# A change to a kernel

A Trainium2 kernel in raw Bass. Each change is traced through the code before it is run; then its result is given, and at the end why.

## The inputs

From the reference program:

~~~python
D_MODEL = 2048
BATCH = 1
SEQ = 256
DEPTH = 1
HEAD_DIM = 128
DIL_GROUPS = ((128, 1), (512, 4), (2048, 16))
HEADS_PER_DIL_GROUP = 4
N_HEADS_A = HEADS_PER_DIL_GROUP * len(DIL_GROUPS)
N_HEADS_B = 4
WIDTH_A = N_HEADS_A * HEAD_DIM
WIDTH_B = N_HEADS_B * HEAD_DIM
A_OUT = HEADS_PER_DIL_GROUP * HEAD_DIM
D_IN = 3 * WIDTH_A + 3 * WIDTH_B + 2 * D_MODEL
D_FF = 5632
CONV_WIDTH = 3
PLE_DIM = 256
BLOCK = 128
RMS_EPS = 1e-6
ALIBI_MAX = 8.0
N_Q_HEADS = 16
N_KV_HEADS = 2
HEAD_DIM_2 = 64
Q_PER_KV = N_Q_HEADS // N_KV_HEADS
WINDOW = 128
ATTN_WIDTH = N_Q_HEADS * HEAD_DIM_2
KV_WIDTH = N_KV_HEADS * HEAD_DIM_2
SSM_GROUP = 16
SSM_GROUPS = 32
SSM_WIDTH = SSM_GROUP * SSM_GROUPS
SSM_STATE = 64
DT_MIN = 0.001
DT_MAX = 0.1
IN_COLS = ATTN_WIDTH + 2 * KV_WIDTH + SSM_WIDTH + 2 * D_MODEL
NEG_BIG = -1e30
_drawn_inputs = setup_inputs
def setup_inputs(seed=0):
    out = dict(first_inputs(seed))
    for name, value in second_inputs(seed + 1).items():
        if name != "x":
            out[name + "_2"] = value
    return out
def setup_inputs(seed=0):
    import zlib
    import numpy as np
    out = dict(_drawn_inputs(seed))
    spreads = {}
    factors = {'conv_b': 6.741,
     'attn_norm_g_2': 8.0,
     'b_in_2': 8.0,
     'attn_sinks_2': 8.0,
     'ssm_a_re_2': 64.0,
     'ssm_a_im_2': 64.0,
     'ssm_log_dt_2': 64.0,
     'ssm_b_re_2': 64.0,
     'ssm_b_im_2': 64.0,
     'ssm_c_re_2': 64.0,
     'ssm_c_im_2': 64.0,
     'b_glu_2': 8.0,
     'ffn_norm_g_2': 5.733,
     'conv_b_2': 8.0,
     'final_norm_g_2': 7.775}
    for name, (base, spread) in spreads.items():
        noise = np.random.default_rng([zlib.crc32(name.encode()), seed]).standard_normal(out[name].shape)
        drawn = base * np.exp(spread * noise) if base else spread * noise
        out[name] = __import__('jax').numpy.asarray(drawn.astype(out[name].dtype))
    for name, factor in factors.items():
        out[name] = (out[name] * factor).astype(out[name].dtype)
    return out
~~~

## The kernel

This version passes the check below. Parts that the changes do not touch are left out, as marked.

~~~python
import math
from contextlib import ExitStack
import numpy as np
import concourse.bass as bass
from concourse import mybir
F32 = mybir.dt.float32
F32R = mybir.dt.float32r
I32 = mybir.dt.int32
ALU = mybir.AluOpType
ACT = mybir.ActivationFunctionType
AX = mybir.AxisListType
P = 128
TOK = 256
D = 2048
DT = D // P
FF = 5632
FT = FF // P
EPS = 1e-6
NEG = -1e30
PIECE_KT = 4
GROUP = 256
RING = 4
CROSSED = ((0, 0), (1, 0), (0, 1), (1, 1), (0, 2), (0, 3), (1, 2), (1, 3))
ACROSS = tuple((s, j) for j in range(4) for s in range(2))
DILATIONS = (1, 4, 16)
QA, KA, VA, QB, KB, VB, GATE_A, GATE_B = 0, 12, 24, 36, 40, 44, 48, 64
HEADS_A, HEADS_B = 12, 4
HEADS_2, KV_2, HD_2 = 16, 2, 64
Q2, K2, V2, U2, GATE_AT, GATE_SSM, PROJ2 = 0, 8, 9, 10, 14, 30, 46
STATE_TILES, STATE_BLOCK, STATE_RING, ROT_RING = 16, 4, 4, 3
ORDER_2 = [U2, U2 + 2, K2] + list(range(Q2, K2, 2)) + list(range(GATE_AT, PROJ2, 2))
LEAD = 4
# ... lines 33 to 42 left out
def which(place, count, n):
    return [u for u in range(count) if place(u) == n]
BLK = 384
TAB = {"dist0": (0, BLK), "dist1": (BLK, BLK), "dist2": (2 * BLK, BLK), "penb": (3 * BLK, BLK),
       "distw": (4 * BLK, BLK),
       "tri": (5 * BLK, P), "ident": (5 * BLK + P, P), "ones": (5 * BLK + 2 * P, P)}
TAB_COLS = 5 * BLK + 3 * P
SIN, COS, NEG_SIN = 0, 1, 2
STATE_IM, STATE_RE = 0, 1
# ... lines 52 to 57 left out
    PAR[_name] = (_at, _n)
    _at += _n
PAR_COLS = _at
class Stage:
    def __init__(self, name, slots, bodies, x, x_ready, evac):
        self.name, self.slots, self.bodies = name, slots, bodies
        self.x, self.x_ready, self.evac = x, x_ready, evac
        self.crossed, self.spare, self.late, self.hi_first = (), None, {}, None
        self.written_out = 1
        self.pieces = [-(-kt // PIECE_KT) for _, _, kt, _ in slots]
        self.ppb = sum(self.pieces)
        assert self.ppb % RING == 0
    def walk(self, first):
        crossed = self.crossed if first else ()
        return list(crossed) + [(s, j) for s, n in enumerate(self.pieces) for j in range(n) if (s, j) not in crossed]
    def through(self, i, s):
        if isinstance(i, int) and i == 0:
            return max(n for n, (at, _) in enumerate(self.walk(True)) if at == s) + 1
        return i * self.ppb + sum(self.pieces[:s + 1])
def place(stages):
    piece = group = 0
    done = {"act": 0, "dve": 0}
    owner, before, last = [], [], {}
    for st in stages:
        st.piece0, st.group0, st.evac0 = piece, group, done[st.evac]
        n = st.bodies * len(st.slots)
        for g in range(n):
            done[st.evac] += 1
            owner.append((st.evac, done[st.evac]))
            at = ("spare", id(st.spare), g) if st.spare and g < 2 else ("bank", (group + g) % 2)
            before.append(last.get(at))
            last[at] = group + g
        piece += st.bodies * st.ppb
        group += n
    for st in stages:
        st.owner, st.before = owner, before
    return piece, group
def build(nc, a, out):
    with ExitStack() as ctx:
        def sb(name, shape, dt=F32, scope=ctx):
            return scope.enter_context(nc.sbuf_tensor(name, shape, dt))
        def sem(name):
            return ctx.enter_context(nc.semaphore(name))
# ... lines 101 to 127 left out
        def table(name):
            at, n = TAB[name]
            return tab[:, at:at + n]
        def param(name, j):
            return par[:, PAR[name][0] + j:PAR[name][0] + j + 1]
        def param_at(name, j):
            return par[:, bass.ds(PAR[name][0] + j, 1)]
        ident, ones, tri = table("ident"), table("ones"), table("tri")
        def over(kept, *buffers):
            with ExitStack() as scope:
                if kept:
                    sb(f"skip{len(names)}", [P, kept], scope=scope)
                names.append(kept)
                return [sb(*b, scope=scope) for b in buffers]
        names = []
        T = TOK
# ... lines 144 to 155 left out
        f_hi, f_lo, gate_y, gate_g, val_y = over(
            0, ("f_hi", [P, FT, T], F32R), ("f_lo", [P, FT, T], F32R), ("gate_y", [P, 2, T]), ("gate_g", [P, 2, T]),
            ("val_y", [P, 2, T]))
        p_hi, p_lo = over(2 * FT * T, ("p_hi", [P, 2, T], F32R), ("p_lo", [P, 2, T], F32R))
# ... lines 160 to 170 left out
        rot_dram = nc.dram_tensor("rot_kept", (STATE_TILES, P, 3 * TOK), F32, kind="Internal").ap()
        b_dram = nc.dram_tensor("b_kept", (STATE_TILES, 96, TOK), F32, kind="Internal").ap()
        c_dram = nc.dram_tensor("c_kept", (P, STATE_TILES * 64), F32, kind="Internal").ap()
        bank = [ctx.enter_context(nc.psum_tensor(f"bank{i}", [P, 512], F32)) for i in range(2)]
        ps_a = [ctx.enter_context(nc.psum_tensor(f"ps_a{i}", [P, 512], F32)) for i in range(2)]
        ps_t = [ctx.enter_context(nc.psum_tensor(f"ps_t{i}", [P, 512], F32)) for i in range(2)]
        ps_o = ctx.enter_context(nc.psum_tensor("ps_o", [P, 512], F32))
        ps_n = ctx.enter_context(nc.psum_tensor("ps_n", [P, 512], F32))
# ... lines 179 to 185 left out
        evacuated = {"act": sem("evac_act"), "dve": sem("evac_dve")}
        x_hi_ready = sem("x_hi_ready")
        split_ready = sem("split_ready")
        f_ready = sem("f_ready")
# ... lines 190 to 195 left out
        gate_act = sem("gate_act")
# ... lines 197 to 219 left out
        stored = sem("stored")
        def cols(w, kt, x0, step, at=0):
            return (a[w], lambda i: i * (step // G * P) + at // G * P, kt, x0)
        def main_x(first):
            return lambda j: (split_ready, first + j + 1)
        act_x, f_x, p_x = (act_hi, act_lo), (f_hi, f_lo), (p_hi, p_lo)
        G = GROUP
        SPLIT = {}
        at = 0
        for name, n in (("mix", 4), ("y1", 2), ("merged", 4), ("ffn", 4), ("ple_in", 1), ("ple_gate", 4),
                        ("mix2", 4), ("ssm_y", 1), ("attn2", 2), ("ssm", 1), ("merged2", 4), ("ffn2", 4)):
            SPLIT[name] = at
            at += n
        tiles = lambda w, ts: [cols(w, 16, 0, 0, t * P) for t in ts]
        branch1 = [s for k in range(2) for s in
                   (cols("w_branch_a", 4, 0, 2 * G, k * G), cols("w_branch_b", 4, 4, 2 * G, k * G))]
        branch2 = [s for k in range(4) for s in
                   (cols("w_branch_attn_2", 8, 0, 4 * G, k * G), cols("w_branch_ssm_2", 4, 12, 4 * G, k * G))]
        pair = lambda w: [cols(w, 16, 0, 2 * G), cols(w, 16, 0, 2 * G, G)]
        quad = lambda w, kt: [cols(w, kt, 0, 4 * G, k * G) for k in range(4)]
        st_in = Stage("in", pair("w_in"), QB // 4, act_x, main_x(SPLIT["mix"]), "dve")
        st_mix = Stage("mix", tiles("w_in", range(QB, QB + 36, 2)), 1, act_x, None, "dve")
        st_rest = Stage("rest", [cols("w_in", 16, 0, 2 * G, (QB + 36) * P), cols("w_in", 16, 0, 2 * G, (QB + 38) * P)],
                        2, act_x, None, "dve")
        st_branch = Stage("branch", branch1, 4, (y_hi, y_lo), lambda j: (split_ready, SPLIT["y1"] + 2), "dve")
        st_out = Stage("out", pair("w_out"), 4, act_x, main_x(SPLIT["merged"]), "act")
        st_up = Stage("up", [cols("w_up", 16, 0, G), cols("w_up", 16, 0, G, FF)], 22, act_x,
                      main_x(SPLIT["ffn"]), "dve")
        st_down = Stage("down", quad("w_down", FT), 2, f_x, lambda j: (f_ready, 2 * j + 2), "act")
        st_ple = Stage("ple", quad("w_ple_in", 2), 2, p_x, main_x(SPLIT["ple_in"]), "act")
        st_gate = Stage("ple_gate", pair("w_ple_gate"), 4, act_x, main_x(SPLIT["ple_gate"]), "act")
        st_in2 = Stage("in2", tiles("w_in_2", ORDER_2[:20]), 1, act_x, main_x(SPLIT["mix2"]), "dve")
        st_in2b = Stage("in2b", tiles("w_in_2", ORDER_2[20:21]), 1, act_x, None, "dve")
        st_glu = Stage("glu", [cols("w_glu_2", 4, 8, 0, k * G) for k in range(4)], 1, (x2_hi, x2_lo),
                       lambda j: (split_ready, SPLIT["ssm_y"] + 1), "act")
        st_in2c = Stage("in2c", tiles("w_in_2", ORDER_2[21:]), 1, act_x, None, "dve")
        st_branch2 = Stage("branch2", branch2, 2, (x2_hi, x2_lo), lambda j: (split_ready, SPLIT["ssm"] + 1), "dve")
        st_out2 = Stage("out2", pair("w_out_2"), 4, act_x, main_x(SPLIT["merged2"]), "dve")
        st_up2 = Stage("up2", [cols("w_up_2", 16, 0, G, FF), cols("w_up_2", 16, 0, G)], 22, act_x,
                       main_x(SPLIT["ffn2"]), "dve")
        st_down2 = Stage("down2", quad("w_down_2", FT), 2, f_x, lambda j: (f_ready, 22 + 2 * j + 2), "dve")
        stages = [st_in, st_mix, st_rest, st_branch, st_out, st_up, st_down, st_ple, st_gate,
                  st_in2, st_in2b, st_glu, st_in2c, st_branch2, st_out2, st_up2, st_down2]
        for st in (st_up, st_gate, st_up2):
            st.crossed = CROSSED
        st_in.crossed, st_in.spare, st_in.written_out, st_in.hi_first = ACROSS, ps_a, 2, 0
        st_in.late = {11: [(0, 0)], 12: [(0, 1)], 15: [(1, 0)]}
        st_up.crossed, st_up.spare, st_up.written_out, st_up.hi_first = ACROSS, ps_a, 2, 8
        st_up.late = {13: [(0, 0)], 14: [(0, 1)], 15: [(1, 0)]}
        st_down.written_out = 2
        st_ple.written_out, st_ple.late = 2, {g + 3: [(g // 4, g % 4)] for g in range(5)}
        st_gate.crossed, st_gate.hi_first = ACROSS, 16
        st_in2.crossed, st_in2.spare, st_in2.hi_first = ACROSS, ps_t, 24
        place(stages)
        def bodies(eng, st, body):
            for i in range(st.written_out):
                body(i, i == 0)
            if st.bodies > st.written_out:
                with eng.Fori(st.written_out, st.bodies) as i:
                    body(i, False)
        def bank_of(st, i, s):
            if st.spare and isinstance(i, int) and i == 0 and s < 2:
                return st.spare[s]
            return bank[(st.group0 + s) % 2]
        def with_epilogue(eng, st, piece, epilogue, beside=None, carried=None, carry_at=None, ahead=0, late=None):
            n = len(st.slots)
            def body(i, first):
                for at, (s, j) in enumerate(st.walk(first)):
                    if not (first and at < ahead):
                        piece(i, at, s)
                    if isinstance(i, int) and beside:
                        beside(i * st.ppb + at)
                    if first and carried and at == (min(3, st.pieces[0] - 1) if carry_at is None else carry_at):
                        carried()
                    if isinstance(i, int) and (late or st.late):
                        for e in (late or st.late).get(i * st.ppb + at, ()) if epilogue else ():
                            epilogue(*e)
                    elif j == min(3, st.pieces[s] - 1) and epilogue and not (first and s == 0):
                        epilogue(i if s else i - 1, (s - 1) % n)
            bodies(eng, st, body)
            return (lambda: epilogue(st.bodies - 1, n - 1)) if epilogue else None
        def stack_u(eng, m):
            k, rows = m % STATE_RING, slice(32 * (m % STATE_BLOCK), 32 * (m % STATE_BLOCK) + 32)
            at = m // STATE_BLOCK % 2
            for j, half in enumerate((u_hi, u_lo, u_hi)):
                eng.dma_start(u_stack[32 * j:32 * j + 32, k, :].bitcast(F32), half[rows, at, :].bitcast(F32)).then_inc(u_landed[k], 16)
        block = ctx.enter_context(nc.Block())
        @block.sync
        def _(sp):
            sp.dma_start(par[:, 0:DT], a["params"][:, 0:DT]).then_inc(first_landed, 16)
            for st in stages:
# ... lines 311 to 341 left out
                def matrices(n):
                    for c in which(lambda c: at_chunk(c) - 3, 4, n):
                        sp.wait_ge(piece_used, st_down.piece0)
                        if c:
                            sp.wait_ge(b_split, c)
                        sp.dma_start(b_raw[0:96, :, :], a["bc_pad"][0:96, 4 * c:4 * c + 4, 0:TOK]).then_inc(b_raw_landed, 16)
                    if n == 20:
                        sp.dma_start(c_raw[:, :, :], a["bc_pad"][:, :, TOK:]).then_inc(c_raw_landed, 16)
                def body(i, first, st=st):
                    at_row = [col(i) if isinstance(i, int) else sp.snap(col(i)) for _, col, _, _ in st.slots]
                    for at, (s, j) in enumerate(st.walk(first)):
# ... lines 353 to 373 left out
                        if st is st_in and first and at == 5:
                            sp.dma_start(tab[:, :], a["tables"]).then_inc(tab_landed, 16)
                        if st is st_mix and at == 0:
                            sp.dma_start(pT[:, :, :], a["pT"]).then_inc(p_landed, 16)
                bodies(sp, st, body)
            for c in range(4):
                sp.wait_ge(split_ready, at + c + 1)
# ... lines 381 to 383 left out
        def _(pe):
            def mm(o, l, r, start, stop):
                return pe.matmul(o, l, r, start=start, stop=stop, skip_group_check=True)
            def stream(st, beside=None):
                xh, xl = st.x
                def body(i, first):
                    for at, (s, j) in enumerate(st.walk(first)):
                        _, _, kt, x0 = st.slots[s]
                        ps = bank_of(st, i, s)
                        if j == 0 and isinstance(i, int):
                            before = st.before[st.group0 + i * len(st.slots) + s]
                            if before is not None:
                                eng, n = st.owner[before]
                                pe.wait_ge(evacuated[eng], n)
                        elif j == 0:
                            pe.wait_ge(evacuated[st.evac], st.evac0 + i * len(st.slots) + s - 1)
                        q = st.piece0 + i * st.ppb + at
                        k = at % RING
                        n = min(PIECE_KT, kt - j * PIECE_KT)
                        if first and s == 0 and st.hi_first is not None:
                            pe.wait_ge(hi_ready, q + 1)
                            for t in range(n):
                                if t % 2 == 0:
                                    pe.wait_ge(x_hi_ready, st.hi_first + 2 * j + t // 2 + 1)
                                for c in range(2):
                                    mm(ps[:, c * TOK:(c + 1) * TOK], w_hi[:, k, t, c * P:(c + 1) * P],
                                       xh[:, x0 + j * PIECE_KT + t, :], j == 0 and t == 0 and c == 0, False)
                            pe.wait_ge(lo_ready, q + 1)
                            for t in range(n):
                                for c in range(2):
                                    mm(ps[:, c * TOK:(c + 1) * TOK], w_lo[:, k, t, c * P:(c + 1) * P],
                                       xh[:, x0 + j * PIECE_KT + t, :], False, False)
                            pe.wait_ge(*st.x_ready(j))
                            for t in range(n):
                                for c in range(2):
                                    last = mm(ps[:, c * TOK:(c + 1) * TOK], w_hi[:, k, t, c * P:(c + 1) * P],
                                              xl[:, x0 + j * PIECE_KT + t, :], False, j == st.pieces[s] - 1 and t == n - 1)
                            last.then_inc(piece_used, 1)
                            if beside:
                                beside(at)
                            continue
                        if first and s == 0 and st.x_ready:
                            pe.wait_ge(*st.x_ready(j))
                        pe.wait_ge(hi_ready, q + 1)
                        for t in range(n):
                            x = x0 + j * PIECE_KT + t
                            for c in range(2):
                                o = ps[:, c * TOK:(c + 1) * TOK]
                                w = w_hi[:, k, t, c * P:(c + 1) * P]
                                mm(o, w, xh[:, x, :], j == 0 and t == 0 and c == 0, False)
                                mm(o, w, xl[:, x, :], False, False)
                        pe.wait_ge(lo_ready, q + 1)
                        for t in range(n):
                            x = x0 + j * PIECE_KT + t
                            for c in range(2):
                                last = mm(ps[:, c * TOK:(c + 1) * TOK], w_lo[:, k, t, c * P:(c + 1) * P],
                                          xh[:, x, :], False, j == st.pieces[s] - 1 and t == n - 1)
                        last.then_inc(piece_used, 1)
                        if isinstance(i, int) and beside:
                            beside(i * st.ppb + at)
                bodies(pe, st, body)
# ... lines 445 to 458 left out
            def sums_beside(n):
                return lambda piece: sum_squares(n) if piece == {0: 7, 2: 9, 5: 3}[n] else None
            def turn_values(n):
                tile = (VA + 2 * n) if n < HEADS_A // 2 else VB + 2 * n - HEADS_A
                if n >= 2:
                    pe.wait_ge(v_kept, n - 1)
                for t in range(4):
                    last = pe.transpose(ps_t[n % 2][:, t * P:(t + 1) * P],
                                        proj1[:, tile + t // 2, (t % 2) * P:(t % 2) * P + P], ident)
                last.then_inc(v_turned, 1)
            def mixer_1(n):
                if n == 4:
                    pe.wait_ge(evacuated["dve"], st_mix.evac0)
                if n in (4, 5, 6):
                    turn_values(2 * n - 8)
# ... lines 474 to 515 left out
                for h in which(at_stick, HEADS_B, n):
# ... lines 517 to 519 left out
                    mm(ps_a[0][:, 0:TOK], k[:, 0:P], q, True, True)
                    mm(ps_a[0][:, TOK:BLK], k[:, P:TOK], q[:, P:TOK], False, True).then_inc(zb_ready, 1)
                for h in which(lambda h: at_stick(h) + 4, HEADS_B, n):
                    pe.wait_ge(sp_ready, h + 1)
# ... lines 524 to 526 left out
                    mm(ps_t[0][:, P:TOK], ones, sp_b[:, TOK:BLK], False, True)
                    mm(ps_t[0][:, TOK:BLK], tri, sp_b[:, TOK:BLK], False, True).then_inc(cum_ready, 1)
            def mixer_2(n):
                if n == 3:
                    sum_squares(4)
                for m in which(at_input, STATE_TILES, n):
# ... lines 533 to 538 left out
                    mm(ps_a[m % 2][:, 0:TOK], b_rows[0:96, ring, 0:P], u, True, True)
                    mm(ps_a[m % 2][:, TOK:], b_rows[0:96, ring, P:], u, False, True).then_inc(v_ready, 1)
                for m in which(lambda m: at_state(m) + 6, STATE_TILES, n):
                    k = m % STATE_BLOCK
# ... lines 543 to 554 left out
                for h in which(at_head, HEADS_2, n):
# ... lines 556 to 562 left out
                    mm(ps_t[0][:, 0:P], q[:, 0:P], k[:, 0:P], True, True)
                    mm(ps_t[0][:, P:BLK], q[:, P:TOK], k, False, True).then_inc(sc_ready, 1)
                for h in which(lambda h: at_head(h) + 5, HEADS_2, n):
                    pe.wait_ge(p_norm, 8 + h + 1)
# ... lines 567 to 604 left out
        def _(act):
            def hi(st):
                def piece(i, j, s):
                    q = st.piece0 + i * st.ppb + j
                    k = j % RING
                    n = min(PIECE_KT, st.slots[s][2])
                    act.wait_ge(raw_landed[k], 16 * (st.piece0 // RING + j // RING + 1) + i * (16 * st.ppb // RING))
                    if not (isinstance(i, int) and q < RING):
                        act.wait_ge(piece_used, q - RING + 1)
                    act.activation(w_hi[:, k, 0:n, :], w_raw[:, k, 0:n, :], ACT.Copy).then_inc(hi_ready, 1)
                return piece
            def ahead(st, pieces):
                for at in pieces:
                    hi(st)(0, at, st.walk(True)[at][0])
            def stream(st, epilogue=None, beside=None, carried=None, carry_at=None, ahead=0, late=None):
                return with_epilogue(act, st, hi(st), epilogue, beside, carried, carry_at, ahead, late)
            def whole(st, i, s):
                act.wait_ge(piece_used, st.piece0 + st.through(i, s))
            def square(n, j, k, src):
                if not (n == 0 and isinstance(j, int) and j < 2):
                    act.wait_ge(sq_used, 8 * pooled(n) + j - 1)
                act.activation(sq_slot(n, k), src, ACT.Square).then_inc(sq_ready, 1)
            def copy_to(st, dst, norm=None):
                def ep(i, s):
                    whole(st, i, s)
                    pair = i * len(st.slots) + s
                    ps = bank_of(st, i, s)[:, :].rearrange("p (c t) -> p c t", c=2)
                    if norm is not None:
                        square(norm, pair, s % 2, ps)
                    act.activation(dst[:, bass.ds(2 * pair, 2), :], ps, ACT.Copy).then_inc(evacuated["act"], 1)
                return ep
            def square_residual(st, n, done, done0):
                def ep(i, s):
                    pair = i * len(st.slots) + s
                    act.wait_ge(done, done0 + pair + 1)
                    square(n, pair, s % 2, hT[:, bass.ds(2 * pair, 2), :])
                return ep
            def root(n):
                act.wait_ge(sum_ready, n + 1)
                act.activation(rstd[:, :], ps_n[:, 0:TOK], ACT.Sqrt, bias=eps[:, 0:1],
                               scale=1.0 / D).then_inc(std_ready, 1)
# ... lines 646 to 667 left out
            def norm_beside(n):
                def beside(piece):
                    if piece < 4:
                        round_up(n, piece)
                    if n == 2 and piece < 4 or n == 0 and 4 <= piece < 8:
                        for j in (2 * (piece % 4), 2 * (piece % 4) + 1):
                            square(n, j, j % 2, hT[:, 2 * j:2 * j + 2, :])
                    if piece == (7 if n else 11):
                        root(n)
                return beside
            def open_gates(st):
                def ep(i, s):
                    n = (st.group0 - st_mix.group0) + i * len(st.slots) + s
                    if st is st_mix and s < 6:
                        return
                    act.wait_ge(evacuated["dve"], st_mix.evac0 + n + 1)
                    x = proj1[:, bass.ds(QB + 2 * n, 2), :]
                    act.activation(x, x, ACT.Tanh, scale=0.5).then_inc(gates_open, 1)
                return ep
            def add_bias(st):
                def ep(i, s):
                    tile = ORDER_2[{st_in2: 0, st_in2b: 20, st_in2c: 21}[st] + s]
                    gate = tile >= GATE_AT
                    act.wait_ge(evacuated["dve"], st.evac0 + s + 1)
                    for c in range(2):
                        x = proj2[:, tile + c, :]
                        if gate:
                            last = act.activation(x, x, ACT.Tanh, scale=0.5, bias=half_bias(tile + c - GATE_AT))
                        else:
                            last = act.activation(x, x, ACT.Identity, bias=param("b_in_2", tile + c))
                    last.then_inc(biased_ready, 1)
                return ep
            def mixer_1(n):
# ... lines 701 to 717 left out
                for u in which(lambda u: at_unit(u) + LEAD + 5, 8, n):
                    k = 3 * P * (u % 2 + 1)
                    act.wait_ge(p_turned, u + 1)
                    if k > 512:
                        act.activation(pT_buf[:, 512:k], ps_t[1][:, 0:k - 512], ACT.Copy)
                    act.activation(pT_buf[:, 0:min(k, 512)], ps_t[0][:, 0:min(k, 512)], ACT.Copy).then_inc(pt_kept, 1)
                for u in which(lambda u: at_unit(u) + LEAD + 7, 8, n):
                    act.wait_ge(o_ready, u + 1)
# ... lines 726 to 738 left out
            def mixer_2(n, last_ple):
# ... lines 740 to 768 left out
                for h in which(lambda h: at_head(h) + LEAD + 6, HEADS_2, n):
                    act.wait_ge(p_turned, 8 + h + 1)
                    act.activation(pT2_buf, ps_t[1][:, 0:BLK], ACT.Copy).then_inc(pt_kept, 1)
                for h in which(lambda h: at_head(h) + LEAD + 3, HEADS_2, n):
                    b, o = s2_buf[:, h % 2, :], 16 * (h % 2)
                    act.wait_ge(recip_ready, 8 + h + 1)
                    act.activation(b[:, 0:P], b[:, 0:P], ACT.Copy, scale=small2[:, o + 10:o + 11])
                    act.activation(b[:, P:BLK], b[:, P:BLK], ACT.Copy, scale=small2[:, o + 11:o + 12]).then_inc(p_norm, 1)
                for h in which(lambda h: at_head(h) + LEAD + 8, HEADS_2, n):
                    if h % 2:
                        act.wait_ge(o_ready, 8 + h // 2 + 1)
                        act.activation(proj2[:, Q2 + h // 2, :], ps_n[:, 0:TOK], ACT.Copy).then_inc(o_kept, 1)
            def gelu_gate(st, base, func):
                def ep(i, s):
                    if s == 0:
                        return
                    act.wait_ge(evacuated["dve"], st.evac0 + 2 * i + 1)
                    if not (isinstance(i, int) and base + i == 0):
                        act.wait_ge(f_ready, base + i)
                    act.activation(gate_g[:, :, :], gate_y[:, :, :], func).then_inc(gate_act, 1)
                return ep
            act.dma_start(hT[:, 0:4, :], a["xT"][:, 0:4, :]).then_inc(x_landed[0], 16)
            act.preload_act_table(ACT.Sqrt)
            act.wait_ge(consts, 1)
            stream(st_in, None, norm_beside(0))
            act.wait_ge(par_landed, 16)
# ... lines 795 to 798 left out
            act.preload_act_table(ACT.Sqrt)
            ahead(st_up, range(3))
            last()
            root(1)
            ahead(st_up, (3,))
            round_up(2, 0)
            round_up(2, 1)
            def beside_up(piece):
                if piece in (5, 7):
                    round_up(2, (piece - 1) // 2)
                if piece in (7, 8):
                    for c in (2 * piece - 14, 2 * piece - 13):
                        x = slice(4 * c, 4 * c + 4)
                        act.activation(eT[:, x, :], hT[:, x, :], ACT.Square).then_inc(quarter_squared, 1)
                if piece == 13:
                    root(2)
# ... lines 815 to 846 left out
            def ple(i, s):
                whole(st_gate, i, s)
                n = i * 2 + s
                if not (isinstance(i, int) and n == 0):
                    act.wait_ge(ple_used, n)
                act.activation(sg[:, :, :], bank_of(st_gate, i, s)[:, :].rearrange("p (c t) -> p c t", c=2),
                               ACT.Sigmoid).then_inc(evacuated["act"], 1)
                if s or not isinstance(i, int) or i:
                    square(4, n - 1, (s - 1) % 2, hT[:, bass.ds(2 * n - 2, 2), :])
# ... lines 856 to 859 left out
            def last_bias():
                bias(0, 18)
                bias(0, 19)
# ... lines 863 to 866 left out
            def glu(i, s):
                whole(st_glu, i, s)
                dst, func = (glu_v, ACT.Identity) if s < 2 else (glu_g, ACT.Sigmoid)
                for c in range(2):
                    last = act.activation(dst[:, 2 * (s % 2) + c, :],
                                          bank_of(st_glu, i, s)[:, c * TOK:(c + 1) * TOK],
                                          func, bias=param("b_glu_2", 2 * s + c))
                last.then_inc(evacuated["act"], 1)
            last = stream(st_glu, glu, None, last, 2)
            last = stream(st_in2c, add_bias(st_in2c), None, last, 0)
# ... lines 877 to 884 left out
        def _(dve):
            def lo(st):
                def piece(i, j, s):
                    q = st.piece0 + i * st.ppb + j
                    k = j % RING
                    n = min(PIECE_KT, st.slots[s][2])
                    dve.wait_ge(hi_ready, q + 1)
                    dve.tensor_tensor(w_lo[:, k, 0:n, :], w_raw[:, k, 0:n, :], w_hi[:, k, 0:n, :].bitcast(F32),
                                      ALU.subtract).then_inc(lo_ready, 1)
                return piece
            def ahead(st, pieces):
                for at in pieces:
                    lo(st)(0, at, st.walk(True)[at][0])
            def stream(st, epilogue=None, beside=None, carried=None, carry_at=None, ahead=0):
                return with_epilogue(dve, st, lo(st), epilogue, beside, carried, carry_at, ahead)
            def whole(st, i, s):
                dve.wait_ge(piece_used, st.piece0 + st.through(i, s))
            def split(src, hi, lo):
                dve.tensor_copy(hi, src)
                dve.drain()
                return dve.tensor_tensor(lo, src, hi.bitcast(F32), ALU.subtract)
            def root(n):
                dve.wait_ge(std_ready, n + 1)
                dve.reciprocal(rstd[:, :], rstd[:, :])
                dve.drain()
            over_tokens = rstd[:, :].unsqueeze(1).to_broadcast([P, 2, TOK])
            def round_off(n, c):
                dve.wait_ge(x_hi_ready, {0: 0, 2: 8, 3: 16, 4: 24, 5: 32}[n] + 2 * c + 2)
                gain = {0: "g_mix_pre", 2: "g_ffn_pre", 3: None, 4: "attn_norm_g_2", 5: "ffn_norm_g_2"}[n]
                if gain is None:
                    x = slice(4 * c, 4 * c + 4)
                    dve.tensor_tensor(act_lo[:, x, :], hT[:, x, :], act_hi[:, x, :].bitcast(F32),
                                      ALU.subtract).then_inc(split_ready, 1)
                    return
                for t in range(4 * c, 4 * c + 4):
                    last = dve.scalar_tensor_tensor(out=act_lo[:, t, :], in0=hT[:, t, :], scalar=param(gain, t),
                                                    in1=act_hi[:, t, :].bitcast(F32), op0=ALU.mult, op1=ALU.subtract)
                last.then_inc(split_ready, 1)
            def round_off_beside(n, ahead=None):
                def beside(piece):
                    if piece < 3:
                        if ahead and piece < 2:
                            ahead(piece + 2)
                        round_off(n, piece + 1)
                    if piece == 7 and n != 3:
                        root(n)
                return beside
            def normed(src, n, c, parts=1):
                k = 4 // parts
                over = rstd[:, :].unsqueeze(1).to_broadcast([P, k, TOK])
                for at in range(0, 4, k):
                    x, t = slice(4 * c + at, 4 * c + at + k), tmp[:, c % 2, at:at + k, :]
                    dve.wait_ge(gained, 8 * n + 2 * c + (at + k) // 2)
                    dve.tensor_tensor(t, src[:, x, :], over, ALU.mult)
                    dve.drain()
                    dve.tensor_tensor(hT[:, x, :], hT[:, x, :], t, ALU.add).then_inc(resid_ready, k // 2)
            def scaled_to(st, dst, pair0=0):
                def ep(i, s):
                    whole(st, i, s)
                    t = (pair0 + i * len(st.slots) + s) * 2
                    dve.tensor_tensor(dst[:, bass.ds(t, 2), :],
                                      bank_of(st, i, s)[:, :].rearrange("p (c t) -> p c t", c=2),
                                      over_tokens, ALU.mult).then_inc(evacuated["dve"], 1)
                return ep
            def mixer_1(n):
# ... lines 950 to 983 left out
                for h in which(lambda h: at_stick(h) + LEAD + 4, HEADS_B, n):
                    dve.wait_ge(cum_ready, h + 1)
                    dve.tensor_tensor(lw_b[:, :], z_b[:, :], ps_t[0][:, 0:BLK], ALU.subtract).then_inc(lw_ready, 1)
            MAG, ZR, ZI, NZR, NZI, POW = 1, 5, 6, 7, 8, 14
            def discretize(part):
# ... lines 989 to 992 left out
                def ts(o, x, s1, s2, op0, op1=None):
                    dve.tensor_scalar(o, x, s1, s2, op0, op1) if op1 is not None else dve.tensor_scalar(o, x, s1, None, op0)
                    dve.drain()
                def tt(o, x, y, op):
                    dve.tensor_tensor(o, x, y, op)
                    dve.drain()
                def stt(o, x, s, y, op0, op1):
                    dve.scalar_tensor_tensor(out=o, in0=x, scalar=s, in1=y, op0=op0, op1=op1)
                    dve.drain()
# ... lines 1002 to 1111 left out
            def mixer_2(n):
# ... lines 1113 to 1141 left out
                if n == at_head(0) - 1:
                    dve.wait_ge(v_turned, 9)
                    dve.tensor_copy(vtok, ps_t[0][:, 0:TOK].rearrange("p (k c) -> p k c", k=2)).then_inc(pad_ready, 1)
                if n == at_head(0) + 1:
                    dve.drain()
# ... lines 1147 to 1200 left out
            def gated_sum(st, proj, gate0, gate1, open_gate, opened):
                n_pair = len(st.slots) // 2
                def ep(i, s):
                    whole(st, i, s)
                    if s == 0 and isinstance(i, int) and i == 0:
                        dve.wait_ge(open_gate, opened)
                    t = (i * n_pair + s // 2) * 2
                    ps = bank_of(st, i, s)[:, :].rearrange("p (c t) -> p c t", c=2)
                    g0, g1 = proj[:, bass.ds(gate0 + t, 2), :], proj[:, bass.ds(gate1 + t, 2), :]
                    g = g1 if s % 2 else g0
                    dve.scalar_tensor_tensor(out=g, in0=g, scalar=1.0, in1=ps, op0=ALU.add, op1=ALU.mult
                                             ).then_inc(evacuated["dve"], 1)
                    if s % 2:
                        dve.drain()
                        dve.tensor_tensor(g0, g0, g1, ALU.add)
                        dve.drain()
                        hi, lo = act_hi[:, bass.ds(t, 2), :], act_lo[:, bass.ds(t, 2), :]
                        dve.tensor_scalar(hi, g0, 0.5, None, ALU.mult)
                        dve.drain()
                        last = dve.scalar_tensor_tensor(out=lo, in0=g0, scalar=0.5, in1=hi.bitcast(F32),
                                                        op0=ALU.mult, op1=ALU.subtract)
                        if s % 4 == 3:
                            last.then_inc(split_ready, 1)
                return ep
            def conv(dst, ps, w, b, tile, half_tiles):
                for c in range(2):
                    x, y = ps[:, c * TOK:(c + 1) * TOK], dst[:, c, :]
                    dve.tensor_scalar(y, x, param_at(w, 2 * half_tiles + tile + c), param_at(b, tile + c), ALU.mult, ALU.add)
                for back in (1, 2):
                    dve.drain()
                    for c in range(2):
                        x, y = ps[:, c * TOK:(c + 1) * TOK - back], dst[:, c, back:]
                        last = dve.scalar_tensor_tensor(out=y, in0=x, scalar=param_at(w, (2 - back) * half_tiles + tile + c),
                                                        in1=y, op0=ALU.mult, op1=ALU.add)
                return last
            def scaled_pairs(st, at):
                def ep(i, s):
                    whole(st, i, s)
                    t = ORDER_2[at + s]
                    dve.tensor_tensor(proj2[:, t:t + 2, :], bank_of(st, i, s)[:, :].rearrange("p (c t) -> p c t", c=2),
                                      over_tokens, ALU.mult).then_inc(evacuated["dve"], 1)
                return ep
            def ffn(st, base, w, b, tiles, value_conv):
                def ep(i, s):
                    whole(st, i, s)
                    ps = bank_of(st, i, s)
                    pair = ps[:, :].rearrange("p (c t) -> p c t", c=2)
                    if s == 0 or value_conv:
                        dve.tensor_tensor(pair, pair, over_tokens, ALU.mult)
                        dve.drain()
                    if s == 0:
                        conv(gate_y, ps, w, b, 2 * i, tiles).then_inc(evacuated["dve"], 1)
                        return
                    if value_conv:
                        conv(val_y, ps, w, b, 2 * i + FT, tiles).then_inc(evacuated["dve"], 1)
                        dve.drain()
                        dve.wait_ge(gate_act, base + i + 1)
                        dve.tensor_tensor(val_y[:, :, :], val_y[:, :, :], gate_g[:, :, :], ALU.mult)
                    else:
                        dve.tensor_tensor(val_y[:, :, :], pair, over_tokens, ALU.mult).then_inc(evacuated["dve"], 1)
                        dve.drain()
                        dve.wait_ge(gate_act, base + i + 1)
                        dve.tensor_tensor(val_y[:, :, :], val_y[:, :, :], gate_g[:, :, :], ALU.mult)
                    dve.drain()
                    split(val_y[:, :, :], f_hi[:, bass.ds(2 * i, 2), :], f_lo[:, bass.ds(2 * i, 2), :]).then_inc(f_ready, 1)
                return ep
            def add_to_residual(st):
                def ep(i, s):
                    whole(st, i, s)
                    h = hT[:, bass.ds((i * len(st.slots) + s) * 2, 2), :]
                    dve.tensor_tensor(h, h, bank_of(st, i, s)[:, :].rearrange("p (c t) -> p c t", c=2),
                                      ALU.add).then_inc(evacuated["dve"], 1)
                return ep
            def ple(i, s):
                n = i * 2 + s
                dve.wait_ge(evacuated["act"], st_gate.evac0 + n + 1)
                h = hT[:, bass.ds(2 * n, 2), :]
                dve.tensor_tensor(sg[:, :, :], sg[:, :, :], eT[:, bass.ds(2 * n, 2), :], ALU.mult)
                dve.drain()
                dve.tensor_tensor(h, h, sg[:, :, :], ALU.add).then_inc(ple_used, 1)
# ... lines 1281 to 1285 left out
            def beside_in(piece):
                if 1 <= piece < 4:
                    round_off(0, piece)
                if piece == 11:
                    root(0)
# ... lines 1291 to 1311 left out
            def beside_up(piece):
# ... lines 1313 to 1323 left out
                    dve.drain()
                if piece == 9:
                    dve.tensor_tensor(eT[:, 0:4, :], eT[:, 0:4, :], eT[:, 8:12, :], ALU.add)
                    dve.drain()
                    dve.tensor_tensor(eT[:, 0:2, :], eT[:, 0:2, :], eT[:, 2:4, :], ALU.add).then_inc(quarters_added, 1)
                if piece == 13:
                    root(2)
            last = stream(st_up, ffn(st_up, 0, "conv_w", "conv_b", 2 * FT, True), beside_up, ahead=4)
            def beside_down(n):
                if n == 4:
                    dve.wait_ge(p_landed, 16)
                    dve.drain()
                    split(pT[:, :, :], p_hi[:, :, :], p_lo[:, :, :]).then_inc(split_ready, 1)
                if n in (5, 11, 15, 22):
                    discretize((5, 11, 15, 22).index(n))
                for c in which(lambda c: at_chunk(c) + 1, 4, n):
                    dve.wait_ge(b_rounded, c + 1)
                    dve.tensor_tensor(b_new[64:96, :, :], b_raw[64:96, :, :], b_new[64:96, :, :].bitcast(F32),
                                      ALU.subtract).then_inc(b_split, 1)
                if n in (25, 26, 28):
                    output_matrices((25, 26, 28).index(n))
                if n in (35, 39):
                    turn_tables((n - 35) // 4)
            last = stream(st_down, None, beside_down, last)
            def fed(c):
                normed(m2T, 1, c)
            def beside_ple(piece):
                if piece == 4:
                    root(3)
                if piece == 6:
                    fed(0)
# ... lines 1355 to 1359 left out
            def beside_gate(piece):
                if piece == 0:
                    fed(1)
                if piece == 1:
                    round_off(3, 1)
                if piece == 2:
                    fed(2)
                if piece == 3:
                    round_off(3, 2)
                    fed(3)
                if piece == 5:
                    round_off(3, 3)
# ... lines 1372 to 1376 left out
            def beside_glu(piece):
                if piece in (1, 3):
                    c = piece // 2
                    if c == 0:
                        dve.wait_ge(o_kept, 16)
                    split(proj2[:, Q2 + 4 * c:Q2 + 4 * c + 4, :], x2_hi[:, 4 * c:4 * c + 4, :],
                          x2_lo[:, 4 * c:4 * c + 4, :]).then_inc(split_ready, 1)
            stream(st_glu, None, beside_glu, last)
            def gate_glu(piece):
                if piece == 2:
                    dve.wait_ge(evacuated["act"], st_glu.evac0 + 4)
                    dve.tensor_tensor(glu_v[:, :, :], glu_v[:, :, :], glu_g[:, :, :], ALU.mult)
                    dve.drain()
                    split(glu_v[:, :, :], x2_hi[:, 12:16, :], x2_lo[:, 12:16, :]).then_inc(split_ready, 1)
# ... lines 1391 to 1393 left out
            def up_beside(piece):
                if piece < 4:
                    round_off(5, piece)
                if piece == 2:
                    last_out()
                    dve.drain()
                if piece == 7:
                    root(5)
# ... lines 1402 to 1412 left out
        def _(pool):
# ... lines 1414 to 1444 left out
            def imaginary(n):
                pool.wait_ge(scans_ready, n + 1)
                pool.drain()
                pool.tensor_tensor(turn_t[:, :, :], scn[:, :, :], rot[:, n % ROT_RING, COS:NEG_SIN + 1, :], ALU.mult)
                pool.drain()
                if n >= 2:
                    pool.wait_ge(x_used, n - 1)
                pool.tensor_tensor(xs[:, n % 2, 1, :], turn_t[:, STATE_IM, :], turn_t[:, STATE_RE, :], ALU.subtract).then_inc(x_im_ready, 1)
            def add_gained(n, src, gain, st, beside=None):
                def scale(j):
                    pool.wait_ge(evacuated["act"], st.evac0 + j + 1)
                    for t in (2 * j, 2 * j + 1):
                        last = pool.tensor_scalar(src[:, t, :], src[:, t, :], param(gain, t), None, ALU.mult)
                    last.then_inc(gained, 1)
                    if beside:
                        beside(j)
                add_squares(n, scale)
            add_squares(0)
            add_gained(1, mT, "g_mix_post", st_out)
            def turned(j):
                first, end = {2: (0, 5), 3: (5, 10), 4: (10, 16)}.get(j, (0, 0))
                for n in range(first, end):
                    rotations(n)
# ... lines 1468 to 1478 left out
    def put(name, v):
        at, n = TAB[name]
        t[:, at:at + n] = v
# ... lines 1482 to 1493 left out
    def put(name, x, rows=1):
        at, n = PAR[name]
        t[:, at:at + n] = np.asarray(x).reshape(rows * n // rows, P).T
# ... lines 1497 to 1505 left out
def padded(v):
    bc = np.zeros((P, STATE_TILES, 2 * P + 64), np.float32)
    for i, part in enumerate(("re", "im")):
        vb, vc = np.asarray(v[f"ssm_b_{part}_2"])[0], np.asarray(v[f"ssm_c_{part}_2"])[0]
        for g in range(32):
            ch, st = 16 * (g % 2), 64 * (g % 2)
            for j in range(3):
                bc[32 * j + ch:32 * j + ch + 16, g // 2, i * P + st:i * P + st + 64] = vb[g].T
            bc[st:st + 64, g // 2, 2 * P + 32 * i + ch:2 * P + 32 * i + ch + 16] = vc[g].T
    return bc
def grouped(w):
    rows, n = w.shape
    return np.ascontiguousarray(w.reshape(rows // P, P, n // GROUP, GROUP).transpose(2, 1, 0, 3)).reshape(
        n // GROUP * P, rows // P * GROUP)
WEIGHTS = ["w_in", "w_branch_a", "w_branch_b", "w_out", "w_up", "w_down", "w_ple_in", "w_ple_gate",
           "w_in_2", "w_glu_2", "w_branch_attn_2", "w_branch_ssm_2", "w_out_2", "w_up_2", "w_down_2"]
def kernel(**inputs):
    import concourse.bacc as bacc
    from concourse.bass_utils import run_bass_kernel_spmd
    def turned(x, tiles):
        return np.ascontiguousarray(np.asarray(x).reshape(TOK, tiles, P).transpose(2, 1, 0))
# ... lines 1527 to 1531 left out
    a = {k: nc.dram_tensor(f"in_{k}", v.shape, mybir.dt.from_np(v.dtype), kind="ExternalInput").ap()
         for k, v in arrays.items()}
    out = nc.dram_tensor("out_T", (P, DT, TOK), F32, kind="ExternalOutput").ap()
# ... lines 1535 to 1539 left out
~~~

## The check

Each version is built for the chip and then run in the instruction-level simulator with its race detector on. The run must end, and the outputs must be finite and agree with the reference within bounds. A version can fail by a data race, a semaphore race, a deadlock, NaN or inf, wrong values, a read of memory that it has not written, or a refusal by the build. The simulator fills memory that was never written with NaN and refuses most reads of bytes that still belong to an earlier tile.

## Change 1, to the kernel above

~~~diff
--- before.py
+++ after.py
@@ -64,6 +64,7 @@
         self.x, self.x_ready, self.evac = x, x_ready, evac
         self.crossed, self.spare, self.late, self.hi_first = (), None, {}, None
         self.written_out = 1
+        self.banks, self.lag = None, 1
         self.pieces = [-(-kt // PIECE_KT) for _, _, kt, _ in slots]
         self.ppb = sum(self.pieces)
         assert self.ppb % RING == 0
@@ -84,7 +85,8 @@
         for g in range(n):
             done[st.evac] += 1
             owner.append((st.evac, done[st.evac]))
-            at = ("spare", id(st.spare), g) if st.spare and g < 2 else ("bank", (group + g) % 2)
+            at = (("spare", id(st.spare), g) if st.spare and g < 2 else ("bank", (group + g) % 2) if st.banks is None
+                  else st.banks[g % len(st.banks)])
             before.append(last.get(at))
             last[at] = group + g
         piece += st.bodies * st.ppb
@@ -243,8 +245,9 @@
                         2, act_x, None, "dve")
         st_branch = Stage("branch", branch1, 4, (y_hi, y_lo), lambda j: (split_ready, SPLIT["y1"] + 2), "dve")
         st_out = Stage("out", pair("w_out"), 4, act_x, main_x(SPLIT["merged"]), "act")
-        st_up = Stage("up", [cols("w_up", 16, 0, G), cols("w_up", 16, 0, G, FF)], 22, act_x,
+        st_up = Stage("up", [cols("w_up", 16, 0, 2 * G, at) for at in (0, FF, G, FF + G)], 11, act_x,
                       main_x(SPLIT["ffn"]), "dve")
+        st_up.banks, st_up.lag = (("bank", 0), ("bank", 1), ("turn", 0), ("turn", 1)), 2
         st_down = Stage("down", quad("w_down", FT), 2, f_x, lambda j: (f_ready, 2 * j + 2), "act")
         st_ple = Stage("ple", quad("w_ple_in", 2), 2, p_x, main_x(SPLIT["ple_in"]), "act")
         st_gate = Stage("ple_gate", pair("w_ple_gate"), 4, act_x, main_x(SPLIT["ple_gate"]), "act")
@@ -264,8 +267,8 @@
             st.crossed = CROSSED
         st_in.crossed, st_in.spare, st_in.written_out, st_in.hi_first = ACROSS, ps_a, 2, 0
         st_in.late = {11: [(0, 0)], 12: [(0, 1)], 15: [(1, 0)]}
-        st_up.crossed, st_up.spare, st_up.written_out, st_up.hi_first = ACROSS, ps_a, 2, 8
-        st_up.late = {13: [(0, 0)], 14: [(0, 1)], 15: [(1, 0)]}
+        st_up.crossed, st_up.spare, st_up.hi_first = ACROSS, ps_a, 8
+        st_up.late = {13: [(0, 0)], 15: [(0, 1)]}
         st_down.written_out = 2
         st_ple.written_out, st_ple.late = 2, {g + 3: [(g // 4, g % 4)] for g in range(5)}
         st_gate.crossed, st_gate.hi_first = ACROSS, 16
@@ -280,6 +283,9 @@
         def bank_of(st, i, s):
             if st.spare and isinstance(i, int) and i == 0 and s < 2:
                 return st.spare[s]
+            if st.banks is not None:
+                kind, n = st.banks[s % len(st.banks)]
+                return (bank if kind == "bank" else ps_t)[n]
             return bank[(st.group0 + s) % 2]
         def with_epilogue(eng, st, piece, epilogue, beside=None, carried=None, carry_at=None, ahead=0, late=None):
             n = len(st.slots)
@@ -289,14 +295,19 @@
                         piece(i, at, s)
                     if isinstance(i, int) and beside:
                         beside(i * st.ppb + at)
-                    if first and carried and at == (min(3, st.pieces[0] - 1) if carry_at is None else carry_at):
-                        carried()
+                    if first and carried:
+                        at0 = min(3, st.pieces[0] - 1) if carry_at is None else carry_at
+                        for n_carried, one_carried in enumerate(carried if isinstance(carried, tuple) else (carried,)):
+                            if at == at0 + 3 * n_carried:
+                                one_carried()
                     if isinstance(i, int) and (late or st.late):
                         for e in (late or st.late).get(i * st.ppb + at, ()) if epilogue else ():
                             epilogue(*e)
-                    elif j == min(3, st.pieces[s] - 1) and epilogue and not (first and s == 0):
-                        epilogue(i if s else i - 1, (s - 1) % n)
+                    elif j == min(3, st.pieces[s] - 1) and epilogue and not (first and s < st.lag):
+                        epilogue(i if s >= st.lag else i - 1, (s - st.lag) % n)
             bodies(eng, st, body)
+            if epilogue and st.lag == 2:
+                return (lambda: epilogue(st.bodies - 1, n - 2)), (lambda: epilogue(st.bodies - 1, n - 1))
             return (lambda: epilogue(st.bodies - 1, n - 1)) if epilogue else None
         def stack_u(eng, m):
             k, rows = m % STATE_RING, slice(32 * (m % STATE_BLOCK), 32 * (m % STATE_BLOCK) + 32)
@@ -396,7 +407,8 @@
                                 eng, n = st.owner[before]
                                 pe.wait_ge(evacuated[eng], n)
                         elif j == 0:
-                            pe.wait_ge(evacuated[st.evac], st.evac0 + i * len(st.slots) + s - 1)
+                            behind = 2 if st.banks is None else len(st.banks)
+                            pe.wait_ge(evacuated[st.evac], st.evac0 + i * len(st.slots) + s + 1 - behind)
                         q = st.piece0 + i * st.ppb + at
                         k = at % RING
                         n = min(PIECE_KT, kt - j * PIECE_KT)
@@ -780,8 +792,9 @@
                         act.activation(proj2[:, Q2 + h // 2, :], ps_n[:, 0:TOK], ACT.Copy).then_inc(o_kept, 1)
             def gelu_gate(st, base, func):
                 def ep(i, s):
-                    if s == 0:
+                    if s % 2 == 0:
                         return
+                    i = i * (len(st.slots) // 2) + s // 2
                     act.wait_ge(evacuated["dve"], st.evac0 + 2 * i + 1)
                     if not (isinstance(i, int) and base + i == 0):
                         act.wait_ge(f_ready, base + i)
@@ -1244,6 +1257,7 @@
                 def ep(i, s):
                     whole(st, i, s)
                     ps = bank_of(st, i, s)
+                    i, s = i * (len(st.slots) // 2) + s // 2, s % 2
                     pair = ps[:, :].rearrange("p (c t) -> p c t", c=2)
                     if s == 0 or value_conv:
                         dve.tensor_tensor(pair, pair, over_tokens, ALU.mult)
~~~

### Trace

1. Hunks in order.
- `Stage` gains `banks` and `lag`.
- `place` keys a group by `st.banks[g % len(st.banks)]` when banks are set.
- `st_up` goes from 2 slots by 22 bodies to 4 slots by 11, on bank[0], bank[1], ps_t[0], ps_t[1], with lag 2.
- `written_out` of `st_up` falls to 1, and `late` becomes `{13: [(0, 0)], 15: [(0, 1)]}`.
- `bank_of` maps "turn" to `ps_t`.
- `with_epilogue` accepts a tuple of carried epilogues, 3 pieces apart, delays epilogues by `lag`, and returns two closures for lag 2.
- The loop wait of PE on `evacuated` uses `behind`.
- `gelu_gate` and `ffn` renumber (i, s) to pair and half. They touch gate_y, gate_g, val_y, f_hi, f_lo, `gate_act`, `f_ready`.

2. Weight columns. FF // G = 22 and the step is 2G. Body i gives row groups 2i, 2i+22, 2i+1, 2i+23 for slots 0 to 3. Body 10 gives 20, 42, 21, 43, the last of 44. Pair number i*2 + s//2 runs 0 to 21, and `bass.ds(2 * i, 2)` ends at tile 43. The comprehension's `at` is local to it, so the outer SPLIT total that `split_ready, at + c + 1` uses is unchanged. Indices agree.

3. PSUM. Body 0 uses ps_a[0], ps_a[1], ps_t[0], ps_t[1]. Are the earlier mixer reads of ps_t done? No `before` exists for ("turn", n). PE reaches st_up only after `x_hi_ready`, which comes from normed data after branch and out. The printed readers are `pT_buf` copies (`pt_kept`) and `lw_b` (`lw_ready`), engine-ordered well before that. Body 1 slot 0 waits evac0+4+0+1-4 = evac0+1 for bank[0], whose last user was st_out. ACT ran `last()` before `round_up(2, 0)`, so that read is behind `x_hi_ready`. ScalarE is strict FIFO. Body 2 slot 0 waits evac0+5, group 4, which is exactly the previous bank[0] user. Body 1 slot 2 waits evac0+3, group 2 in ps_t[0]. Body 10 slot 3 waits evac0+40, group 39. The recurrence holds.

4. Epilogue order. `walk(True)` places slots 0 and 1 at 0..7, slot 2 at 8..11, slot 3 at 12..15. Late runs (0,0) at 13 and (0,1) at 15. In body 1 the j==3 points give (0,2), (0,3), (1,0), (1,1) at pieces 19, 23, 27, 31. `whole` for (0,2) through a register is 0*16+12 = 12, and for (1,0) it is 16+4 = 20. Body 10 ends with (10,1), leaving (10,2) and (10,3). Each runs once, in order.

5. Deadlock in the stream? PE at piece 24 needs evac0+3, which DVE gives at 19. At piece 28 it needs evac0+4, given at 23. DVE's (0,3) at 23 waits `gate_act` 2, which ACT issues at its own 23 after hi(23), needing only piece 19 used. No cycle.

6. gate_y and gate_g inside st_up. ACT for pair n waits evac0+2n+1 and `f_ready` n. DVE's value epilogue waits `gate_act` n+1 before the next pair's conv rewrites gate_y. So within the stage both buffers are protected by one handshake per pair.

7. The carried pair. DVE runs `last = stream(st_up, ...)` and then `stream(st_down, None, beside_down, last)`. Here `at0 = min(3, 11 - 1) = 3`, so (10,2) runs at st_down piece 3 and (10,3) at piece 6. PE needs `f_ready` 22 only at j = 10 (2j+2 = 22), and DVE posts it at 6, so st_down does not hang here. ACT's st_down call is in a left-out range; the printed part does not show its carry_at.

8. What lies between pieces 3 and 6 on DVE? `beside_down(4)` runs `split(pT[:, :, :], p_hi[:, :, :], p_lo[:, :, :])`. Where is p_hi? The first `over(0, ...)` allocates f_hi and f_lo, FT*T columns each, then gate_y, gate_g and val_y of 2*T columns each. The next is `over(2 * FT * T, ("p_hi", ...), ("p_lo", ...))`. Its skip tensor is fp32 `[P, kept]` with kept = 2*44*256 = 22528 columns, exactly f_hi plus f_lo. Both scopes close on return, so both start at the same base. Hence p_hi lies on gate_y and p_lo on gate_g.

9. Before the change, the one carried epilogue at piece 3 was the value half. It waited `gate_act`, so gate_y had been read, and consumed gate_g before piece 4 overwrote both. Now DVE at piece 3 runs (10,2), pair 21's gate half: conv writes gate_y and increments evacuated to evac0+43. At piece 4 it waits `p_landed`, drains, and writes pT over gate_y and gate_g. `p_landed` comes from a load queued in st_mix, so it says nothing about ACT.

10. Does anything make that split wait for ACT's gelu of pair 21? ACT's closure (10,3) waits `evacuated["dve"]` evac0+43 and `f_ready` 21, both posted no later than DVE's piece 3, then reads gate_y and writes gate_g. Its result `gate_act` 22 is awaited by DVE only in (10,3), at piece 6, after the split. DVE's lo(4) waits `hi_ready` for piece 4; ACT with default carry places the gelu after hi(6). Nothing orders the gelu's gate_y read with the p_hi write, nor its gate_g write with the p_lo write.

11. Could an ACT carry in the left-out lines close it? An earlier ACT position could put the gelu before hi(4) in program order only if (10,3) ran by ACT piece 3. The tuple's second element is at at0+3, so that needs at0 = 0; the same call for one carried closure, with the default, gives 3. Even a gelu issued before hi(4) would then be ordered, but the hazard persists on DVE alone: at piece 6, (10,3) writes val_y and reads `gate_g` at `val_y * gate_g`, while p_lo was written there at piece 4. The pT data would be multiplied into pair 21 in place of the gelu. No ACT carry position is harmless.

12. Consequences beyond this. With the default position, the likely timing has DVE's split at 4 before ACT's gelu at 6. ACT would then read pT's high part as the gate and overwrite p_lo, damaging st_ple as well. On the chip the values would be finite but wrong, and two unordered pairs of accesses precede that.

13. Weighing. PSUM rotation, column order, loop waits and the epilogue sequence all close. The fault is the split carry across `beside_down(4)`: DVE's p_hi/p_lo writes against ACT's gate_y read and gate_g write, with no semaphore between. The race detector is expected to report it first; wrong values are the second reading. The forecast is a data race in SBUF.

Verdict before the run: it fails with a data race (chance of passing: 4 in 100).

### Result

The version failed with a data race.

~~~text
RaceCondition: Single-core race (core 0)
READ(gate_y) without proper synchronization with prior op WRITE(p_hi) which is DVE instruction #956, but this READ is only synchronized with DVE instructions through #954.
Prior Instruction I-20702 : DVE TensorCopy out=[dt.float32r@p_hi_set:[[512, 128], [1, 512]]] in=[dt.float32@pT_set:[[512, 128], [1, 512]]] 
Current Instruction I-17756 : ACT Activation wait:S[f_ready]>=21 out=[dt.float32@gate_g_set:[[512, 128], [1, 512]]] in=[dt.float32@gate_y_set:[[512, 128], [1, 512]], 0, 1, 0] func=ActivationFunctionType.Gelu_apprx_tanh  update:S[gate_act]++1
~~~

## Trying a fix

Steps 8 to 10 found it: ACT's I-17756 is pair 21's gelu reading `gate_y`. DVE's I-20702 is the `p_hi` copy over it, instruction #956, while ACT is synchronized only through #954. Both carried closures must precede `beside_down(4)`, so `3 * n_carried` goes.

~~~diff
--- before.py
+++ after.py
@@ -298,6 +298,6 @@
                     if first and carried:
                         at0 = min(3, st.pieces[0] - 1) if carry_at is None else carry_at
-                        for n_carried, one_carried in enumerate(carried if isinstance(carried, tuple) else (carried,)):
-                            if at == at0 + 3 * n_carried:
+                        if at == at0:
+                            for one_carried in carried if isinstance(carried, tuple) else (carried,):
                                 one_carried()
                     if isinstance(i, int) and (late or st.late):
~~~

DVE runs (10, 2) and (10, 3) at piece 3, so its wait for `gate_act` 22 and its read of `gate_g` precede the split at piece 4. ACT's gelu needs only `evac0 + 43` and `f_ready` 21, and DVE's lo(3) needs only hi(3), so no cycle follows with the default position. The left-out ACT call and an overlap hidden behind this race remain the risk. A pass is likely. Chance of passing: 87 in 100.

The patched version passed the check.

The run confirms that the race is gone and that no other fault shows in the simulator; the patched version was not run on a chip. The patch cures the fault and gives up the three-piece gap between the carried closures. It keeps the four banks and the lag in the loop. "Both carried closures must precede `beside_down(4)`" is too strong: a split moved behind the second closure would also follow its `gate_act` wait.

## Why change 1 failed

The rule comes from the code and the message: where two engines access the same bytes and at least one of them writes, a chain of semaphore waits must order the accesses, and on one engine, PE's matmuls apart, the kernel puts a wait or an explicit drain between dependent ones. Before the change only the value half was carried, at piece 3, and its `gate_act` wait stood in front of the split at piece 4.

The outputs on hardware may be wrong too (not run): the Trainium skill's page "Trainium Architecture — The Big Picture" says the engines run independently unless a semaphore stands between them, so the Gelu can read pT's rounded part.

The trace in hindsight. Steps 8 to 10 decided it and hold: the 22528-column skip, the split at piece 4 between carried epilogues at 3 and 6, and the missing order against the Gelu. The second pair, the Gelu's write of `gate_g` against the `p_lo` write, is not named by the message; the patched version orders it by the same move.

Steps 7, 10 and 11 rest in part on the left-out ACT call into `st_down`, and so does the patch's argument that no cycle follows; its run ended without a deadlock. Step 11's alternative positions for ACT and step 12's damage to `st_ple` were not run. The rotation of PSUM banks and the loop waits in steps 3 to 6 are supported by the patched version, which keeps them.

To carry over. When a software-pipeline lag is lengthened so that one more epilogue is carried into the next stage, check each piece hook that now runs between the carried epilogues for writes to buffers overlaid on what those epilogues still use.
